# A change to a kernel

A Trainium2 kernel in Tile. Each change is traced through the code before it is run; then its result is given, and at the end why.

## The inputs

From the reference program:

~~~python
D_MODEL = 2048
BATCH = 1
SEQ = 256
DEPTH = 2
N_A = DEPTH // 2
N_B = DEPTH - N_A
EPS = 1e-6
D_FF = 4 * D_MODEL
GLA_HEADS = 4
GLA_DK = (D_MODEL // 2) // GLA_HEADS
GLA_DV = D_MODEL // GLA_HEADS
GLA_GATE_RANK = 16
GLA_GATE_TAU = 16.0
GLA_CHUNK = 64
GLA_QK = GLA_HEADS * GLA_DK
GLA_VV = GLA_HEADS * GLA_DV
GLA_IN = 2 * GLA_QK + 2 * GLA_VV + GLA_GATE_RANK
SWA_HEAD_DIM = 64
SWA_Q_HEADS = D_MODEL // SWA_HEAD_DIM
SWA_KV_HEADS = SWA_Q_HEADS // 8
SWA_GROUP = SWA_Q_HEADS // SWA_KV_HEADS
SWA_WINDOW = 128
SWA_BLOCK = 128
kernel_name = "yoco_gla_swa_sink_hybrid"
_drawn_inputs = setup_inputs
def setup_inputs(seed: int = 0) -> dict:
    key = jax.random.key(seed)
    ks = jax.random.split(key, 20)
    n = jax.random.normal
    f = jnp.float32
    D = D_MODEL
    kvw = SWA_KV_HEADS * SWA_HEAD_DIM
    return {
        "x": n(ks[0], (BATCH, SEQ, D), f),
        "norm_mix": 1.0 + 0.02 * n(ks[1], (DEPTH, D), f),
        "norm_mlp": 1.0 + 0.02 * n(ks[2], (DEPTH, D), f),
        "mlp_w1": n(ks[3], (DEPTH, D, D_FF), f) * D ** -0.5,
        "mlp_w2": n(ks[4], (DEPTH, D_FF, D), f) * D_FF ** -0.5,
        "a_w_in": n(ks[5], (N_A, D, GLA_IN), f) * D ** -0.5,
        "a_w_g2": n(ks[6], (N_A, GLA_GATE_RANK, GLA_QK), f) * GLA_GATE_RANK ** -0.5,
        "a_b_g": 0.1 * n(ks[7], (N_A, GLA_QK), f),
        "a_g_o": 1.0 + 0.02 * n(ks[8], (N_A, GLA_DV), f),
        "a_w_o": n(ks[9], (N_A, GLA_VV, D), f) * GLA_VV ** -0.5,
        "kv_norm": 1.0 + 0.02 * n(ks[10], (D,), f),
        "kv_w_k": n(ks[11], (D, kvw), f) * D ** -0.5,
        "kv_w_v": n(ks[12], (D, kvw), f) * D ** -0.5,
        "kv_g_k": 1.0 + 0.02 * n(ks[13], (SWA_HEAD_DIM,), f),
        "b_w_q": n(ks[14], (N_B, D, SWA_Q_HEADS * SWA_HEAD_DIM), f) * D ** -0.5,
        "b_g_q": 1.0 + 0.02 * n(ks[15], (N_B, SWA_HEAD_DIM), f),
        "b_sinks": 0.5 * n(ks[16], (N_B, SWA_Q_HEADS), f),
        "b_w_o": n(ks[17], (N_B, SWA_Q_HEADS * SWA_HEAD_DIM, D), f) * D ** -0.5,
    }
def setup_inputs(seed=0):
    import zlib
    import numpy as np
    out = dict(_drawn_inputs(seed))
    spreads = {}
    factors = {'a_g_o': 5.132, 'kv_norm': 8.0, 'kv_g_k': 8.0, 'b_g_q': 8.0, 'b_sinks': 34.54}
    for name, (base, spread) in spreads.items():
        noise = np.random.default_rng([zlib.crc32(name.encode()), seed]).standard_normal(out[name].shape)
        drawn = base * np.exp(spread * noise) if base else spread * noise
        out[name] = __import__('jax').numpy.asarray(drawn.astype(out[name].dtype))
    for name, factor in factors.items():
        out[name] = (out[name] * factor).astype(out[name].dtype)
    return out
~~~

## The kernel

This version passes the check below.

~~~python
from contextlib import ExitStack
import concourse.bass as bass
import concourse.tile as tile
from concourse import mybir
from concourse.masks import make_identity
from concourse._compat import with_exitstack
F32 = mybir.dt.float32
F32R = mybir.dt.float32r
I32 = mybir.dt.int32
AF = mybir.ActivationFunctionType
ALU = mybir.AluOpType
AX = mybir.AxisListType
PSUM = bass.MemoryType.PSUM
P = 128
T = 256
NT = T // P
D = 2048
KT = D // P
C = 512
NC4 = D // C
FF = 8192
EPS = 1e-6
H = 4
DK = 256
DV = 512
RANK = 16
TAU = 16.0
GLR0 = 6144
LEVELS = (64, 32, 16, 8, 4, 2, 1)
HD = 64
GRP = 8
NEG = -3.0e38
WS = 3
WHL = 2
WPRI = 100
LV = 2
MX = 2
SQ = (2, 3)
SA = (3, 5)
SB = (7, 9)
SC = (9, 11)
@with_exitstack
def yoco_kernel(ctx: ExitStack, tc: tile.TileContext, x, norm_mix, norm_mlp, mlp_w1, mlp_w2, a_w_in, a_w_g2, a_b_g,
                a_g_o, a_w_o, kv_norm, kv_w_k, kv_w_v, kv_g_k, b_w_q, b_g_q, b_sinks, b_w_o, out):
    nc = tc.nc
    x = x[0]
    out = out[0]
    const = ctx.enter_context(tc.tile_pool(name="const", bufs=1))
    xp = ctx.enter_context(tc.tile_pool(name="xp", bufs=1))
    actp = ctx.enter_context(tc.tile_pool(name="actp", bufs=8))
    wp = ctx.enter_context(tc.tile_pool(name="wp", bufs=2))
    sm = ctx.enter_context(tc.tile_pool(name="sm", bufs=2))
    psA = ctx.enter_context(tc.tile_pool(name="psA", bufs=4, space=PSUM))
    psT = ctx.enter_context(tc.tile_pool(name="psT", bufs=2, space=PSUM))
    psM = ctx.enter_context(tc.tile_pool(name="psM", bufs=2, space=PSUM))
    due, now = {}, [0]
    def later(n, fn):
        due.setdefault(now[0] + n, []).append(fn)
    def tick():
        now[0] += 1
        for fn in due.pop(now[0], ()):
            fn()
    def mm(o, l, r, start=True, stop=True, **kw):
        nc.tensor.matmul(o, lhsT=l, rhs=r, start=start, stop=stop, **kw)
    xn = []
    for c in range(NC4):
        xn.append(actp.tile([P, NT, C], F32, name="xn", tag="ah" if c % 2 else "al"))
        nc.scalar.dma_start(out=xn[c], in_=x[:, c * C:(c + 1) * C].rearrange("(t p) n -> p t n", p=P))
    ident = const.tile([P, P], F32, name="ident")
    make_identity(nc, ident)
    identr = const.tile([P, P], F32R, name="identr")
    nc.vector.tensor_copy(out=identr, in_=ident)
    ones = const.tile([P, P], F32, name="ones")
    nc.gpsimd.memset(ones, 1.0)
    graw = const.tile([80, P], F32, name="graw")
    for i, src in enumerate((norm_mix[0], norm_mlp[0], norm_mix[1], norm_mlp[1], kv_norm)):
        nc.gpsimd.dma_start(out=graw[16 * i:16 * (i + 1), :], in_=src.rearrange("(k p) -> k p", p=P))
    gT = const.tile([P, 80], F32, name="gT")
    gps = psM.tile([P, C], F32, name="gps", tag="ms")
    nc.tensor.transpose(out=gps[:, :80], in_=graw, identity=ident[:80, :80])
    nc.vector.tensor_copy(out=gT, in_=gps[:, :80])
    G_MIX0, G_MLP0, G_MIX1, G_MLP1, G_KV = (16 * i for i in range(5))
    mhalf = const.tile([P, 8], F32, name="mhalf")
    nc.gpsimd.memset(mhalf, -0.5)
    def split_w(parts, step=4):
        ws = wp.tile([P, 4, C], F32, name="ws", tag="ws", bufs=WS)
        wh = wp.tile([P, 4, C], F32R, name="wh", tag="wh", bufs=WHL)
        wl = wp.tile([P, 4, C], F32R, name="wl", tag="wl", bufs=WHL)
        with tc.high_priority(offset=WPRI):
            for k in range(0, 4, step):
                ks = slice(k, k + step)
                o = 0
                for ap in parts:
                    n = ap.shape[1]
                    nc.sync.dma_start(out=ws[:, ks, o:o + n],
                                      in_=ap[k * P:(k + step) * P].rearrange("(k p) n -> p k n", p=P))
                    o += n
                nc.scalar.copy(out=wh[:, ks, :o], in_=ws[:, ks, :o])
                nc.vector.tensor_sub(out=wl[:, ks, :o], in0=ws[:, ks, :o], in1=wh.bitcast(F32)[:, ks, :o])
        return wh, wl
    def piece(w, col, n=C):
        return lambda kq: [w[kq * C:(kq + 1) * C, col:col + n]]
    def gemm_mov(src, act, evac, first=None, step=4):
        accs = []
        def run(kq):
            if kq == 0:
                accs.extend(psA.tile([P, C], F32, name="acc", tag="acc") for _ in range(NT))
                if first:
                    for t in range(NT):
                        first(t, accs[t])
            wh, wl = split_w(src(kq), step)
            ah, al = act[kq]
            for k in range(4):
                for t in range(NT):
                    tt = slice(t * P, (t + 1) * P)
                    st, sp = not first and kq == 0 and k == 0, kq == 3 and k == 3
                    mm(accs[t], ah[:, k, tt], wh[:, k], st, False, skip_group_check=True)
                    mm(accs[t], ah[:, k, tt], wl[:, k], False, False, skip_group_check=True)
                    mm(accs[t], al[:, k, tt], wh[:, k], False, sp, skip_group_check=True)
                if k == 1:
                    tick()
            if kq == 3:
                for t in range(NT):
                    evac(t, accs[t])
            tick()
        return run
    def gemm_sta(src, act, evac, widths=(P, P, P, P), step=4):
        nf = len(widths)
        accs = []
        def run(kq):
            if kq == 0:
                accs.extend(psA.tile([P, 2, T], F32, name="acc", tag="acc") for _ in range((nf + 1) // 2))
            wh, wl = split_w(src(kq), step)
            ah, al = act[kq]
            for k in range(4):
                for f in range(nf):
                    st, sp = kq == 0 and k == 0 and f % 2 == 0, kq == 3 and k == 3
                    o = accs[f // 2][:widths[f], f % 2, :]
                    fs = slice(f * P, f * P + widths[f])
                    mm(o, wh[:, k, fs], ah[:, k], st, False, skip_group_check=True)
                    mm(o, wl[:, k, fs], ah[:, k], False, False, skip_group_check=True)
                    mm(o, wh[:, k, fs], al[:, k], False, sp, skip_group_check=True)
                if k == 1:
                    tick()
            if kq == 3:
                for b, acc in enumerate(accs):
                    evac(b, acc)
            tick()
        return run
    def go_all(run):
        for kq in range(4):
            run(kq)
    def new_act():
        return (actp.tile([P, 4, T], F32R, name="ah", tag="ah"), actp.tile([P, 4, T], F32R, name="al", tag="al"))
    def scaled(act, kt, src, gcol):
        ah, al = act
        nc.scalar.activation(out=ah[:, kt], in_=src, func=AF.Copy, scale=gcol)
        nc.vector.scalar_tensor_tensor(out=al[:, kt], in0=src, scalar=gcol, in1=ah.bitcast(F32)[:, kt], op0=ALU.mult,
                                       op1=ALU.subtract)
    def rsqrt(o, v, src, mul, n):
        nc.vector.tensor_scalar(out=v, in0=src, scalar1=mul, scalar2=EPS, op0=ALU.mult, op1=ALU.add)
        nc.gpsimd.tensor_tensor(out=o, in0=v, in1=mhalf[:, :n], op=ALU.pow)
    def new_ss():
        return sm.tile([P, 2, T], F32, name="ss", tag="ss")
    def add_ss(ss, xt, init):
        if init:
            nc.gpsimd.tensor_mul(out=ss, in0=xt, in1=xt)
            return
        sq = sm.tile([P, 2, T], F32, name="sq", tag="sq")
        nc.gpsimd.tensor_mul(out=sq, in0=xt, in1=xt)
        nc.gpsimd.tensor_add(out=ss, in0=ss, in1=sq)
    def rstd_of(r, ss):
        ps = psM.tile([P, C], F32, name="rps", tag="ms")
        for t in range(NT):
            for j in range(2):
                mm(ps[:, t:t + 1], ss[:, j, t * P:(t + 1) * P], ones[:, 0:1], j == 0, j == 1)
        v = sm.tile([P, NT], F32, name="rv", tag="rv")
        rsqrt(r, v, ps[:, :NT], 1.0 / D, NT)
    def along(rb, r):
        ps = psM.tile([P, C], F32, name="rps", tag="ms")
        for t in range(NT):
            rw = sm.tile([P, P], F32, name="rw", tag="rw")
            nc.vector.tensor_scalar(out=rw, in0=ones, scalar1=r[:, t:t + 1], scalar2=None, op0=ALU.mult)
            mm(ps[:, t * P:(t + 1) * P], rw, ident)
        nc.scalar.copy(out=rb, in_=ps[:, :T])
    def twice(rb):
        return rb.rearrange("p (o n) -> p o n", o=1).broadcast_to([P, 2, T])
    xt = [xp.tile([P, 4, T], F32, name=f"xt{c}") for c in range(NC4)]
    ssq = sm.tile([P, NT, NC4], F32, name="ssq", tag="ssq", bufs=1)
    act0 = []
    for c in range(NC4):
        act0.append(new_act())
        for kk in range(2):
            tp = psT.tile([P, 2, T], F32, name="tp", tag="tp")
            for k in range(2):
                for t in range(NT):
                    kt = 2 * kk + k
                    nc.tensor.transpose(out=tp[:, k, t * P:(t + 1) * P], in_=xn[c][:, t, kt * P:(kt + 1) * P],
                                        identity=ident)
            for k in range(2):
                kt = 2 * kk + k
                scaled(act0[c], kt, tp[:, k], gT[:, G_MIX0 + c * 4 + kt:G_MIX0 + c * 4 + kt + 1])
            nc.vector.tensor_copy(out=xt[c][:, 2 * kk:2 * kk + 2], in_=tp)
    for c in range(NC4):
        for t in range(NT):
            junk = sm.tile([P, C], F32, name="junk", tag="junk", bufs=1)
            nc.scalar.activation(out=junk, in_=xn[c][:, t], func=AF.Square, accum_out=ssq[:, t, c:c + 1])
    sst = sm.tile([P, NT], F32, name="sst", tag="sst", bufs=1)
    nc.vector.tensor_reduce(out=sst, in_=ssq, axis=AX.X, op=ALU.add)
    rstd = sm.tile([P, NT], F32, name="rstd", tag="rstd")
    rsqrt(rstd, sst, sst, 1.0 / D, NT)
    rb = sm.tile([P, T], F32, name="rb", tag="rb")
    later(6, lambda: along(rb, rstd))
    rb2 = twice(rb)
    ga = ExitStack()
    gp = ga.enter_context(tc.tile_pool(name="gp", bufs=1))
    g2 = ga.enter_context(tc.tile_pool(name="g2", bufs=2))
    cum = gp.tile([P, P], F32, name="cum")
    nc.gpsimd.memset(cum, 1.0 / TAU)
    nc.gpsimd.affine_select(out=cum, in_=cum, compare_op=ALU.is_ge, fill=0.0, base=0, pattern=[[1, P]],
                            channel_multiplier=-1)
    masks = {}
    for s in LEVELS:
        nb = P // (2 * s)
        m = gp.tile([P, nb, s], F32, name=f"mask{s}")
        nc.gpsimd.memset(m, 1.0)
        nc.gpsimd.affine_select(out=m, in_=m, compare_op=ALU.is_ge, fill=0.0, base=0, pattern=[[-2 * s, nb], [0, s]],
                                channel_multiplier=1)
        nc.gpsimd.affine_select(out=m, in_=m, compare_op=ALU.is_ge, fill=0.0, base=s - 1,
                                pattern=[[2 * s, nb], [0, s]], channel_multiplier=-1)
        masks[s] = m
    go = gp.tile([P, DV], F32, name="go")
    nc.gpsimd.dma_start(out=go, in_=a_g_o[0].rearrange("(o n) -> o n", o=1).broadcast_to([P, DV]))
    wg2 = gp.tile([P, 1024], F32, name="wg2")
    nc.gpsimd.dma_start(out=wg2[96:112, :], in_=a_w_g2[0])
    nc.gpsimd.dma_start(out=wg2[112:113, :], in_=a_b_g)
    zin = gp.tile([P, T], F32, name="zin")
    nc.gpsimd.memset(zin[96:128, :], 1.0)
    def evac_glr(b, acc):
        nc.vector.tensor_mul(out=zin[96:112, :], in0=acc[96:112, 0, :], in1=rb[96:112, :])
    la = [actp.tile([P, 1024], F32, name="la", tag="ah") for _ in range(NT)]
    bT, qT, kTt = ([actp.tile([P, 4, NT, P], F32, name=n, tag=tag) for _ in range(2)]
                   for n, tag in (("bT", "ah"), ("qT", "al"), ("kTt", "al")))
    AT = gp.tile([P, 3, H, P], F32, name="AT")
    nc.gpsimd.memset(AT, 0.0)
    def gate(t, hh):
        cs = slice(hh * C, (hh + 1) * C)
        zp = psM.tile([P, C], F32, name="zp", tag="ms")
        mm(zp, zin[96:113, t * P:(t + 1) * P], wg2[96:113, cs])
        e = g2.tile([P, C], F32, name="e", tag="e")
        nc.scalar.activation(out=e, in_=zp, func=AF.Abs)
        nc.scalar.activation(out=e, in_=e, func=AF.Exp, scale=-1.0)
        nc.scalar.activation(out=e, in_=e, func=AF.Ln, bias=1.0)
        nc.vector.scalar_tensor_tensor(out=la[t][:, cs], in0=zp, scalar=0.0, in1=e, op0=ALU.min, op1=ALU.subtract)
    def cumsum(c2):
        bp = psM.tile([P, 2, NT, P], F32, name="bp", tag="ms")
        for j in range(2):
            for t in range(NT):
                mm(bp[:, j, t, :], la[t][:, (2 * c2 + j) * P:(2 * c2 + j + 1) * P], cum)
        nc.scalar.copy(out=bT[c2 // 2][:, 2 * (c2 % 2):2 * (c2 % 2) + 2], in_=bp)
    def level(s, hp):
        nb = P // (2 * s)
        def v(a):
            return a[hp].rearrange("p c t (b n) -> p (c t b) n", n=2 * s)
        m = g2.tile([P, 4, NT, P], F32, name="mlev", tag="mlev")
        mv = m.rearrange("p c t (b n) -> p (c t b) n", n=2 * s)
        b, q, k = v(bT), v(qT), v(kTt)
        n = 4 * NT * nb
        ref = b[:, :, s - 1:s].broadcast_to([P, n, s])
        nc.vector.tensor_sub(out=mv[:, :, s:], in0=b[:, :, s:], in1=ref)
        if s > 1:
            nc.gpsimd.tensor_sub(out=mv[:, :, :s], in0=ref, in1=b[:, :, :s])
            nc.scalar.activation(out=m, in_=m, func=AF.Exp)
            nc.gpsimd.tensor_mul(out=mv[:, :, :s], in0=mv[:, :, :s], in1=k[:, :, :s])
        else:
            nc.scalar.activation(out=mv[:, :, s:], in_=mv[:, :, s:], func=AF.Exp)
            nc.gpsimd.tensor_copy(out=mv[:, :, :s], in_=k[:, :, :s])
        nc.vector.tensor_mul(out=mv[:, :, s:], in0=mv[:, :, s:], in1=q[:, :, s:])
        later(LV, lambda: level_gram(s, hp, m))
    def level_gram(s, hp, m):
        nb = P // (2 * s)
        gp_ = psM.tile([P, NT, 2, nb, s], F32, name="gram", tag="ms")
        for t in range(NT):
            for h in range(2):
                for d in range(2):
                    rhs = m[:, 2 * h + d, t, :].rearrange("p (b n) -> p b n", n=2 * s)[:, :, s:]
                    mm(gp_[:, t, h], m[:, 2 * h + d, t, :], rhs, d == 0, d == 1)
        for t in range(NT):
            dst = AT[:, t, 2 * hp:2 * hp + 2, :].rearrange("p h (b n) -> p h b n", n=2 * s)[:, :, :, s:]
            mk = masks[s].rearrange("p (o b) n -> p o b n", o=1).broadcast_to([P, 2, nb, s]).bitcast(I32)
            nc.vector.copy_predicated(out=dst, mask=mk, data=gp_[:, t])
    def diag(hp):
        gp_ = psM.tile([P, NT, 2, P], F32, name="gram", tag="ms")
        for t in range(NT):
            for h in range(2):
                for d in range(2):
                    mm(gp_[:, t, h], kTt[hp][:, 2 * h + d, t], qT[hp][:, 2 * h + d, t], d == 0, d == 1)
        mk = ident.rearrange("p (o n) -> p o n", o=1).broadcast_to([P, 2, P]).bitcast(I32)
        for t in range(NT):
            nc.vector.copy_predicated(out=AT[:, t, 2 * hp:2 * hp + 2], mask=mk, data=gp_[:, t])
    def cross(hp):
        b, q, k = bT[hp], qT[hp], kTt[hp]
        m = g2.tile([P, 4, NT, P], F32, name="mlev", tag="mlev")
        ref = b[:, :, 0, P - 1:P].broadcast_to([P, 4, P])
        nc.vector.tensor_sub(out=m[:, :, 0], in0=ref, in1=b[:, :, 0])
        nc.scalar.activation(out=m[:, :, 0], in_=m[:, :, 0], func=AF.Exp)
        nc.scalar.activation(out=m[:, :, 1], in_=b[:, :, 1], func=AF.Exp)
        nc.gpsimd.tensor_mul(out=m[:, :, 0], in0=m[:, :, 0], in1=k[:, :, 0])
        nc.vector.tensor_mul(out=m[:, :, 1], in0=m[:, :, 1], in1=q[:, :, 1])
        def gram():
            gp_ = psM.tile([P, 2, P], F32, name="gram", tag="ms")
            for h in range(2):
                for d in range(2):
                    mm(gp_[:, h], m[:, 2 * h + d, 0], m[:, 2 * h + d, 1], d == 0, d == 1)
            nc.scalar.copy(out=AT[:, 2, 2 * hp:2 * hp + 2], in_=gp_)
        later(LV, gram)
    w_in = a_w_in[0]
    go_all(gemm_sta(piece(w_in, GLR0 - 96, 112), act0, evac_glr, widths=(112,), step=1))
    for hh in range(2):
        for t in range(NT):
            later(1 + 2 * hh + t, lambda t=t, hh=hh: gate(t, hh))
    for c2 in range(4):
        later(8 + c2, lambda c2=c2: cumsum(c2))
    for c in range(2):
        def evac_k(b, acc, c=c):
            o = kTt[c][:, 2 * b:2 * b + 2].rearrange("p c t n -> p c (t n)")
            nc.vector.tensor_mul(out=o, in0=acc, in1=rb2)
        def evac_q(b, acc, c=c):
            o = qT[c][:, 2 * b:2 * b + 2].rearrange("p c t n -> p c (t n)")
            nc.vector.scalar_tensor_tensor(out=o, in0=acc, scalar=DK ** -0.5, in1=rb2, op0=ALU.mult, op1=ALU.mult)
        go_all(gemm_sta(piece(w_in, 1024 + c * C), act0, evac_k))
        go_all(gemm_sta(piece(w_in, c * C), act0, evac_q))
        later(2, lambda c=c: diag(c))
        for i, s in enumerate(LEVELS):
            later(1 + 2 * i, lambda s=s, c=c: level(s, c))
        later(1 + 2 * len(LEVELS), lambda c=c: cross(c))
    vs, gs = {}, {}
    def mix(h, t, act):
        op = psM.tile([P, DV], F32, name="op", tag="ms")
        if t == 0:
            mm(op, AT[:, 0, h], vs[h, 0])
        else:
            mm(op, AT[:, 2, h], vs[h, 0], True, False)
            mm(op, AT[:, 1, h], vs[h, 1], False, True)
        junk = sm.tile([P, C], F32, name="junk", tag="junk", bufs=1)
        ov = sm.tile([P, 2], F32, name="ov", tag="ov")
        nc.scalar.activation(out=junk, in_=op, func=AF.Square, accum_out=ov[:, 0:1])
        rsqrt(ov[:, 1:2], ov[:, 0:1], ov[:, 0:1], 1.0 / DV, 1)
        og = g2.tile([P, DV], F32, name="og", tag="og")
        nc.vector.scalar_tensor_tensor(out=og, in0=op, scalar=ov[:, 1:2], in1=gs[h, t], op0=ALU.mult, op1=ALU.mult)
        oh = g2.tile([P, DV], F32R, name="oh", tag="oh")
        ol = g2.tile([P, DV], F32R, name="ol", tag="ol")
        nc.scalar.copy(out=oh, in_=og)
        nc.gpsimd.tensor_sub(out=ol, in0=og, in1=oh.bitcast(F32))
        def flip():
            tt = slice(t * P, (t + 1) * P)
            for src, dst in ((oh, act[0]), (ol, act[1])):
                tp = psT.tile([P, 4, P], F32R, name="tp", tag="tp")
                for k in range(4):
                    nc.tensor.transpose(out=tp[:, k, :], in_=src[:, k * P:(k + 1) * P], identity=identr)
                nc.scalar.copy(out=dst[:, :, tt], in_=tp.bitcast(F32))
        later(MX, flip)
    acto = [None] * H
    def mix_head(h, t):
        if t == 0:
            acto[h] = new_act()
        mix(h, t, acto[h])
    for h in range(H):
        def evac_v(t, acc, h=h):
            v = g2.tile([P, DV], F32, name="v", tag="v", bufs=4)
            nc.scalar.activation(out=v, in_=acc, func=AF.Copy, scale=rstd[:, t:t + 1])
            vs[h, t] = v
        def evac_r(t, acc, h=h):
            g = g2.tile([P, DV], F32, name="g", tag="g", bufs=4)
            nc.scalar.activation(out=g, in_=acc, func=AF.Silu, scale=rstd[:, t:t + 1])
            nc.gpsimd.tensor_mul(out=g, in0=g, in1=go)
            gs[h, t] = g
        go_all(gemm_mov(piece(w_in, 2048 + h * C), act0, evac_v))
        go_all(gemm_mov(piece(w_in, 4096 + h * C), act0, evac_r))
        for t in range(NT):
            later(2 + t, lambda h=h, t=t: mix_head(h, t))
    def finish(ss, acts, gains, c, b):
        add_ss(ss, xt[c][:, 2 * b:2 * b + 2], c == 0 and b == 0)
        for a, g in zip(acts, gains):
            if b == 0:
                a.append(new_act())
            for kt in range(2 * b, 2 * b + 2):
                scaled(a[c], kt, xt[c][:, kt], gT[:, g + c * 4 + kt:g + c * 4 + kt + 1])
    def residual(w, act, gains):
        ss = new_ss()
        acts = [[] for _ in gains]
        def gemm(c):
            def evac(b, acc):
                xs = xt[c][:, 2 * b:2 * b + 2]
                nc.vector.tensor_add(out=xs, in0=acc, in1=xs)
                finish(ss, acts, gains, c, b)
            return gemm_sta(piece(w, c * C), act, evac)
        runs = [gemm(c) for c in range(NC4)]
        for c, kq in ((0, 0), (0, 1), (0, 2), (1, 0), (1, 1), (1, 2)):
            runs[c](kq)
        assert not due
        for c, kq in ((0, 3), (1, 3)):
            runs[c](kq)
        for c in (2, 3):
            go_all(runs[c])
        return acts, ss
    (actm,), ss = residual(a_w_o[0], acto, (G_MLP0,))
    ga.close()
    def mlp(w1, w2, act, ss, gains):
        mx = ExitStack()
        mp = mx.enter_context(tc.tile_pool(name="mp", bufs=2))
        r = sm.tile([P, NT], F32, name="rstd", tag="rstd")
        rb = sm.tile([P, T], F32, name="rb", tag="rb")
        later(2, lambda: rstd_of(r, ss))
        later(4, lambda: along(rb, r))
        rb2 = twice(rb)
        nss = new_ss() if gains else None
        acts = [[] for _ in gains]
        ys = {}
        for g in range(4):
            us = []
            for c in range(NC4):
                u = new_act()
                us.append(u)
                def evac_u(b, acc, u=u):
                    ah, al = u
                    bs = slice(2 * b, 2 * b + 2)
                    m = mp.tile([P, 2, T], F32, name="m", tag="m")
                    m2 = mp.tile([P, 2, T], F32, name="m2", tag="m2")
                    nc.scalar.activation(out=m, in_=acc, func=AF.Relu)
                    nc.gpsimd.tensor_mul(out=m, in0=m, in1=rb2)
                    nc.scalar.activation(out=ah[:, bs], in_=m, func=AF.Square)
                    nc.gpsimd.tensor_mul(out=m2, in0=m, in1=m)
                    nc.vector.tensor_sub(out=al[:, bs], in0=m2, in1=ah.bitcast(F32)[:, bs])
                go_all(gemm_sta(piece(w1, g * D + c * C), act, evac_u))
            for c in range(NC4):
                if gains:
                    def evac_x(b, acc, c=c):
                        xs = xt[c][:, 2 * b:2 * b + 2]
                        nc.vector.tensor_add(out=xs, in0=acc, in1=xs)
                        if g == 3:
                            finish(nss, acts, gains, c, b)
                    go_all(gemm_sta(piece(w2[g * D:(g + 1) * D], c * C), us, evac_x))
                else:
                    def add_x(t, acc, c=c):
                        for k in range(4):
                            mm(acc[:, k * P:(k + 1) * P], xt[c][:, k, t * P:(t + 1) * P], ident, k == 0, False,
                               skip_group_check=True)
                    def evac_y(t, acc, c=c):
                        if g == 0:
                            ys[c, t] = mp.tile([P, C], F32, name="y", tag="y", bufs=8)
                            nc.scalar.copy(out=ys[c, t], in_=acc)
                            return
                        nc.vector.tensor_add(out=ys[c, t], in0=acc, in1=ys[c, t])
                        if g == 3:
                            nc.sync.dma_start(out=out[t * P:(t + 1) * P, c * C:(c + 1) * C], in_=ys[c, t])
                    go_all(gemm_mov(piece(w2[g * D:(g + 1) * D], c * C), us, evac_y, add_x if g == 0 else None))
        mx.close()
        return acts, nss
    (actk, actq), ss = mlp(mlp_w1[0], mlp_w2[0], actm, ss, (G_KV, G_MIX1))
    rstd = sm.tile([P, NT], F32, name="rstd", tag="rstd")
    later(2, lambda: rstd_of(rstd, ss))
    sa = ExitStack()
    sp = sa.enter_context(tc.tile_pool(name="sp", bufs=1))
    s2 = sa.enter_context(tc.tile_pool(name="s2", bufs=2))
    own = sp.tile([P, P], F32, name="own")
    nc.gpsimd.memset(own, 1.0)
    nc.gpsimd.affine_select(out=own, in_=own, compare_op=ALU.is_ge, fill=0.0, base=0, pattern=[[-1, P]],
                            channel_multiplier=1)
    bias0 = sp.tile([P, P], F32, name="bias0")
    nc.gpsimd.memset(bias0, 0.0)
    nc.gpsimd.affine_select(out=bias0, in_=bias0, compare_op=ALU.is_ge, fill=NEG, base=0, pattern=[[-1, P]],
                            channel_multiplier=1)
    ownT = sp.tile([P, P], F32, name="ownT")
    nc.gpsimd.memset(ownT, 1.0)
    nc.gpsimd.affine_select(out=ownT, in_=ownT, compare_op=ALU.is_ge, fill=0.0, base=0, pattern=[[1, P]],
                            channel_multiplier=-1)
    prevT = sp.tile([P, P], F32, name="prevT")
    nc.gpsimd.tensor_sub(out=prevT, in0=ones, in1=ownT)
    sink = sp.tile([P, 32], F32, name="sink")
    nc.gpsimd.dma_start(out=sink, in_=b_sinks.broadcast_to([P, 32]))
    gk = sp.tile([P, 2, HD], F32, name="gk")
    nc.gpsimd.dma_start(out=gk[:, 0], in_=kv_g_k.rearrange("(o n) -> o n", o=1).broadcast_to([P, HD]))
    nc.gpsimd.dma_start(out=gk[:, 1], in_=b_g_q.broadcast_to([P, HD]))
    gkq = sp.tile([P, 1, HD], F32, name="gkq")
    nc.vector.scalar_tensor_tensor(out=gkq[:, 0], in0=gk[:, 0], scalar=HD ** -0.5, in1=gk[:, 1], op0=ALU.mult,
                                   op1=ALU.mult)
    def rows(m, n):
        return m.rearrange("p (o n) -> p o n", o=1).broadcast_to([P, n, P])
    kh = sp.tile([P, 4, NT, P], F32R, name="kh")
    kl = sp.tile([P, 4, NT, P], F32R, name="kl")
    vv = sp.tile([P, NT, 4, HD], F32, name="vv")
    def head_norm(acc, n, t):
        sq = s2.tile([P, n, HD], F32, name="hsq", tag="hsq", bufs=1)
        nc.scalar.activation(out=sq, in_=acc, func=AF.Square, scale=rstd[:, t:t + 1])
        hv = s2.tile([P, 2, 8], F32, name="hv", tag="hv")
        nc.vector.tensor_reduce(out=hv[:, 0, :n], in_=sq, axis=AX.X, op=ALU.add)
        rsqrt(hv[:, 1, :n], hv[:, 0, :n], hv[:, 0, :n], 1.0 / HD, n)
        return hv[:, 1:2, :n].rearrange("p o n -> p n o").broadcast_to([P, n, HD])
    def flip(src, n, dst):
        for i in range(0, n, 4):
            tp = psT.tile([P, 4, P], F32R, name="tp", tag="tp")
            for j in range(4):
                nc.tensor.transpose(out=tp[:, j, :], in_=src(i + j), identity=identr)
            nc.scalar.copy(out=dst(i), in_=tp.bitcast(F32))
    def evac_kv(t, acc):
        a = acc.rearrange("p (h d) -> p h d", d=HD)
        rq = head_norm(a[:, 0:4], 4, t)
        kn = s2.tile([P, 4, 1, HD], F32, name="kn", tag="kn")
        nc.vector.scalar_tensor_tensor(out=kn[:, :, 0], in0=a[:, 0:4], scalar=rstd[:, t:t + 1], in1=rq, op0=ALU.mult,
                                       op1=ALU.mult)
        nc.scalar.activation(out=vv[:, t], in_=a[:, 4:8], func=AF.Copy, scale=rstd[:, t:t + 1])
        nc.vector.tensor_mul(out=kn[:, :, 0], in0=kn[:, :, 0], in1=gkq.broadcast_to([P, 4, HD]))
        khl = s2.tile([P, 2, 4, 2, HD], F32R, name="khl", tag="qhl")
        kn2 = kn.broadcast_to([P, 4, 2, HD])
        nc.scalar.copy(out=khl[:, 0], in_=kn2)
        nc.vector.tensor_sub(out=khl[:, 1], in0=kn2, in1=khl.bitcast(F32)[:, 0])
        later(2 + t, lambda: flip(lambda i: khl[:, i // 4, i % 4].rearrange("p a d -> p (a d)"), 8,
                                  lambda i: (kh, kl)[i // 4][:, :, t]))
    go_all(gemm_mov(lambda kq: [kv_w_k[kq * C:(kq + 1) * C, :], kv_w_v[kq * C:(kq + 1) * C, :]], actk, evac_kv))
    acta = [None] * 4
    qTs = {}
    def evac_q2(g):
        def evac(t, acc):
            a = acc.rearrange("p (h d) -> p h d", d=HD)
            rq = head_norm(a, 8, t)
            qn = s2.tile([P, 8, HD], F32, name="qn", tag="qn")
            nc.vector.scalar_tensor_tensor(out=qn, in0=a, scalar=rstd[:, t:t + 1], in1=rq, op0=ALU.mult, op1=ALU.mult)
            qhl = s2.tile([P, 8, 2, HD], F32R, name="qhl", tag="qhl")
            nc.scalar.copy(out=qhl[:, :, 0], in_=qn)
            nc.gpsimd.tensor_sub(out=qhl[:, :, 1], in0=qn, in1=qhl.bitcast(F32)[:, :, 0])
            q = s2.tile([P, 8, P], F32R, name="qTt", tag="qTt")
            later(SQ[t], lambda: flip(lambda i: qhl[:, i].rearrange("p a d -> p (a d)"), 8, lambda i: q[:, i:i + 4]))
            qTs[g, t] = q
        return evac
    def scores(g, t, sc):
        q = qTs[g, t]
        n = 4 if t == 0 else 2
        for i in range(0, 8, n):
            ps = psM.tile([P, n, t + 1, P], F32, name="sps", tag="ms")
            for j in range(n):
                o = ps[:, j].rearrange("p w n -> p (w n)")
                for kk, (st, sp_) in ((kh, (True, False)), (kl, (False, True))):
                    mm(o, q[:, i + j], kk[:, g, :t + 1].rearrange("p w n -> p (w n)"), st, sp_)
            d = sc[:, i:i + n]
            if t == 0:
                nc.vector.tensor_add(out=d, in0=ps[:, :, 0], in1=rows(bias0, n))
            else:
                nc.scalar.copy(out=d, in_=ps[:, :, 0])
                nc.vector.copy_predicated(out=d, mask=rows(own, n).bitcast(I32), data=ps[:, :, 1])
    def softmax(g, t, sc):
        sk = sink[:, 8 * g:8 * g + 8]
        st = s2.tile([P, 4, 8], F32, name="st", tag="st")
        nmx, es, su, rd = (st[:, i] for i in range(4))
        nc.vector.tensor_reduce(out=nmx, in_=sc, axis=AX.X, op=ALU.max)
        nc.vector.tensor_max(out=nmx, in0=nmx, in1=sk)
        nc.vector.tensor_sub(out=es, in0=sk, in1=nmx)
        nc.vector.tensor_scalar(out=nmx, in0=nmx, scalar1=-1.0, scalar2=None, op0=ALU.mult)
        nc.scalar.activation(out=es, in_=es, func=AF.Exp)
        for h in range(8):
            nc.scalar.activation(out=sc[:, h], in_=sc[:, h], func=AF.Exp, bias=nmx[:, h:h + 1],
                                 accum_out=su[:, h:h + 1])
        nc.vector.tensor_add(out=rd, in0=su, in1=es)
        nc.vector.reciprocal(out=rd, in_=rd)
        nc.gpsimd.tensor_mul(out=sc, in0=sc, in1=st[:, 3].rearrange("p (b o) -> p b o", o=1).broadcast_to([P, 8, P]))
    def masked(t, sc):
        scp = sc.rearrange("p (a f) n -> p f a n", f=2)
        pos = []
        for f in range(2):
            tp = psT.tile([P, 4, P], F32, name="tp", tag="tp")
            for p in range(4):
                nc.tensor.transpose(out=tp[:, p, :], in_=scp[:, f, p], identity=ident)
            po = s2.tile([P, 4, P], F32, name="po", tag="po")
            if t == 0:
                nc.scalar.copy(out=po, in_=tp)
                pos.append(((po, 0),))
            else:
                pv = s2.tile([P, 4, P], F32, name="pv", tag="pv")
                for o, m in ((po, ownT), (pv, prevT)):
                    nc.vector.tensor_mul(out=o, in0=tp, in1=rows(m, 4))
                pos.append(((po, 1), (pv, 0)))
        return pos
    def weighted(g, t, pos):
        if acta[g] is None:
            acta[g] = new_act()
        ah, al = acta[g]
        ops = psM.tile([P, 4, P], F32, name="ops", tag="ms")
        for f in range(2):
            for i, (p, w) in enumerate(pos[f]):
                mm(ops[f * HD:(f + 1) * HD], vv[:, w, g], p, i == 0, i == t)
        tt = slice(t * P, (t + 1) * P)
        nc.scalar.copy(out=ah[:, :, tt], in_=ops)
        nc.vector.tensor_sub(out=al[:, :, tt], in0=ops, in1=ah.bitcast(F32)[:, :, tt])
    def attend(g):
        sc, pos = {}, {}
        def a(t):
            sc[t] = s2.tile([P, 8, P], F32, name="sc", tag="sc")
            scores(g, t, sc[t])
            softmax(g, t, sc[t])
        def b(t):
            pos[t] = masked(t, sc[t])
        for t in range(NT):
            later(SA[t], lambda t=t: a(t))
            later(SB[t], lambda t=t: b(t))
            later(SC[t], lambda t=t: weighted(g, t, pos[t]))
    for g in range(4):
        go_all(gemm_mov(piece(b_w_q[0], g * C), actq, evac_q2(g)))
        attend(g)
    (actm,), ss = residual(b_w_o[0], acta, (G_MLP1,))
    sa.close()
    mlp(mlp_w1[1], mlp_w2[1], actm, ss, ())
_INS = ["x", "norm_mix", "norm_mlp", "mlp_w1", "mlp_w2", "a_w_in", "a_w_g2", "a_b_g", "a_g_o", "a_w_o", "kv_norm",
        "kv_w_k", "kv_w_v", "kv_g_k", "b_w_q", "b_g_q", "b_sinks", "b_w_o"]
_OUTS = [((1, 256, 2048), "float32")]
def kernel(**inputs):
    import numpy as _np
    import concourse.bacc as _bacc
    import concourse.tile as _tile
    from concourse import mybir as _mybir
    from concourse.bass_utils import run_bass_kernel_spmd as _run
    nc = _bacc.Bacc("TRN2", target_bir_lowering=False, num_devices=1)
    arrays, args = {}, []
    for name in _INS:
        a = _np.ascontiguousarray(inputs[name])
        arrays[f"in_{name}_dram"] = a
        args.append(nc.dram_tensor(f"in_{name}_dram", a.shape, _mybir.dt.from_np(a.dtype), kind="ExternalInput").ap())
    for i, (shape, dtype) in enumerate(_OUTS):
        dt = _mybir.dt.from_np(_np.dtype(dtype))
        args.append(nc.dram_tensor(f"out_{i}_dram", shape, dt, kind="ExternalOutput").ap())
    with _tile.TileContext(nc) as tc:
        yoco_kernel(tc, *args)
    r = _run(nc, [arrays], core_ids=[0])
    got = tuple(r.results[0][f"out_{i}_dram"] for i in range(len(_OUTS)))
    return got[0]
~~~

## The check

Each version is built for the chip and then run in the instruction-level simulator with its race detector on. The run must end, and the outputs must be finite and agree with the reference within bounds. A version can fail by a data race, a semaphore race, a deadlock, NaN or inf, wrong values, a read of memory that it has not written, or a refusal by the build. The simulator fills memory that was never written with NaN and refuses most reads of bytes that still belong to an earlier tile. Tile gives a tile its slot at its first write; tiles of one tag take their slots in the order in which the code first writes them, while other ready work may be reordered; a deadlock over slots is found when the kernel is built.

## Change 1, to the kernel above

~~~diff
--- before.py
+++ after.py
@@ -33,6 +33,7 @@
 WS = 3
 WHL = 2
 WPRI = 100
+SPL = 2
 LV = 2
 MX = 2
 SQ = (2, 3)
@@ -62,10 +63,6 @@
             fn()
     def mm(o, l, r, start=True, stop=True, **kw):
         nc.tensor.matmul(o, lhsT=l, rhs=r, start=start, stop=stop, **kw)
-    xn = []
-    for c in range(NC4):
-        xn.append(actp.tile([P, NT, C], F32, name="xn", tag="ah" if c % 2 else "al"))
-        nc.scalar.dma_start(out=xn[c], in_=x[:, c * C:(c + 1) * C].rearrange("(t p) n -> p t n", p=P))
     ident = const.tile([P, P], F32, name="ident")
     make_identity(nc, ident)
     identr = const.tile([P, P], F32R, name="identr")
@@ -73,13 +70,14 @@
     ones = const.tile([P, P], F32, name="ones")
     nc.gpsimd.memset(ones, 1.0)
     graw = const.tile([80, P], F32, name="graw")
-    for i, src in enumerate((norm_mix[0], norm_mlp[0], norm_mix[1], norm_mlp[1], kv_norm)):
-        nc.gpsimd.dma_start(out=graw[16 * i:16 * (i + 1), :], in_=src.rearrange("(k p) -> k p", p=P))
+    nc.scalar.dma_start(out=graw[0:32, :], in_=norm_mix.rearrange("l (k p) -> (l k) p", p=P))
+    nc.scalar.dma_start(out=graw[32:64, :], in_=norm_mlp.rearrange("l (k p) -> (l k) p", p=P))
+    nc.scalar.dma_start(out=graw[64:80, :], in_=kv_norm.rearrange("(k p) -> k p", p=P))
     gT = const.tile([P, 80], F32, name="gT")
     gps = psM.tile([P, C], F32, name="gps", tag="ms")
     nc.tensor.transpose(out=gps[:, :80], in_=graw, identity=ident[:80, :80])
     nc.vector.tensor_copy(out=gT, in_=gps[:, :80])
-    G_MIX0, G_MLP0, G_MIX1, G_MLP1, G_KV = (16 * i for i in range(5))
+    G_MIX0, G_MIX1, G_MLP0, G_MLP1, G_KV = (16 * i for i in range(5))
     mhalf = const.tile([P, 8], F32, name="mhalf")
     nc.gpsimd.memset(mhalf, -0.5)
     def split_w(parts, step=4):
@@ -95,8 +93,10 @@
                     nc.sync.dma_start(out=ws[:, ks, o:o + n],
                                       in_=ap[k * P:(k + step) * P].rearrange("(k p) n -> p k n", p=P))
                     o += n
-                nc.scalar.copy(out=wh[:, ks, :o], in_=ws[:, ks, :o])
-                nc.vector.tensor_sub(out=wl[:, ks, :o], in0=ws[:, ks, :o], in1=wh.bitcast(F32)[:, ks, :o])
+                for j in range(k, k + step, min(step, SPL)):
+                    js = slice(j, j + min(step, SPL))
+                    nc.scalar.copy(out=wh[:, js, :o], in_=ws[:, js, :o])
+                    nc.vector.tensor_sub(out=wl[:, js, :o], in0=ws[:, js, :o], in1=wh.bitcast(F32)[:, js, :o])
         return wh, wl
     def piece(w, col, n=C):
         return lambda kq: [w[kq * C:(kq + 1) * C, col:col + n]]
@@ -188,30 +188,32 @@
     xt = [xp.tile([P, 4, T], F32, name=f"xt{c}") for c in range(NC4)]
     ssq = sm.tile([P, NT, NC4], F32, name="ssq", tag="ssq", bufs=1)
     act0 = []
-    for c in range(NC4):
+    def load_x(c):
+        xn = actp.tile([P, NT, C], F32, name="xn", tag="ah" if c % 2 else "al")
+        nc.sync.dma_start(out=xn, in_=x[:, c * C:(c + 1) * C].rearrange("(t p) n -> p t n", p=P))
         act0.append(new_act())
         for kk in range(2):
             tp = psT.tile([P, 2, T], F32, name="tp", tag="tp")
             for k in range(2):
                 for t in range(NT):
                     kt = 2 * kk + k
-                    nc.tensor.transpose(out=tp[:, k, t * P:(t + 1) * P], in_=xn[c][:, t, kt * P:(kt + 1) * P],
+                    nc.tensor.transpose(out=tp[:, k, t * P:(t + 1) * P], in_=xn[:, t, kt * P:(kt + 1) * P],
                                         identity=ident)
             for k in range(2):
                 kt = 2 * kk + k
                 scaled(act0[c], kt, tp[:, k], gT[:, G_MIX0 + c * 4 + kt:G_MIX0 + c * 4 + kt + 1])
             nc.vector.tensor_copy(out=xt[c][:, 2 * kk:2 * kk + 2], in_=tp)
-    for c in range(NC4):
         for t in range(NT):
             junk = sm.tile([P, C], F32, name="junk", tag="junk", bufs=1)
-            nc.scalar.activation(out=junk, in_=xn[c][:, t], func=AF.Square, accum_out=ssq[:, t, c:c + 1])
-    sst = sm.tile([P, NT], F32, name="sst", tag="sst", bufs=1)
-    nc.vector.tensor_reduce(out=sst, in_=ssq, axis=AX.X, op=ALU.add)
+            nc.scalar.activation(out=junk, in_=xn[:, t], func=AF.Square, accum_out=ssq[:, t, c:c + 1])
     rstd = sm.tile([P, NT], F32, name="rstd", tag="rstd")
-    rsqrt(rstd, sst, sst, 1.0 / D, NT)
     rb = sm.tile([P, T], F32, name="rb", tag="rb")
-    later(6, lambda: along(rb, rstd))
     rb2 = twice(rb)
+    def rstd_x():
+        sst = sm.tile([P, NT], F32, name="sst", tag="sst", bufs=1)
+        nc.vector.tensor_reduce(out=sst, in_=ssq, axis=AX.X, op=ALU.add)
+        rsqrt(rstd, sst, sst, 1.0 / D, NT)
+        later(1, lambda: along(rb, rstd))
     ga = ExitStack()
     gp = ga.enter_context(tc.tile_pool(name="gp", bufs=1))
     g2 = ga.enter_context(tc.tile_pool(name="g2", bufs=2))
@@ -315,25 +317,38 @@
             nc.scalar.copy(out=AT[:, 2, 2 * hp:2 * hp + 2], in_=gp_)
         later(LV, gram)
     w_in = a_w_in[0]
-    go_all(gemm_sta(piece(w_in, GLR0 - 96, 112), act0, evac_glr, widths=(112,), step=1))
+    def gemm_k(c, step=4):
+        def evac_k(b, acc):
+            o = kTt[c][:, 2 * b:2 * b + 2].rearrange("p c t n -> p c (t n)")
+            nc.vector.tensor_mul(out=o, in0=acc, in1=rb2)
+        return gemm_sta(piece(w_in, 1024 + c * C), act0, evac_k, step=step)
+    def gemm_q(c):
+        def evac_q(b, acc):
+            o = qT[c][:, 2 * b:2 * b + 2].rearrange("p c t n -> p c (t n)")
+            nc.vector.scalar_tensor_tensor(out=o, in0=acc, scalar=DK ** -0.5, in1=rb2, op0=ALU.mult, op1=ALU.mult)
+        return gemm_sta(piece(w_in, c * C), act0, evac_q)
+    def levels(hp):
+        later(2, lambda: diag(hp))
+        for i, s in enumerate(LEVELS):
+            later(1 + 2 * i, lambda s=s: level(s, hp))
+        later(1 + 2 * len(LEVELS), lambda: cross(hp))
+    run = gemm_k(0, step=1)
+    for c in range(NC4):
+        load_x(c)
+        if c == NC4 - 1:
+            later(1, rstd_x)
+        run(c)
+    go_all(gemm_sta(piece(w_in, GLR0 - 96, 112), act0, evac_glr, widths=(112,)))
     for hh in range(2):
         for t in range(NT):
             later(1 + 2 * hh + t, lambda t=t, hh=hh: gate(t, hh))
     for c2 in range(4):
-        later(8 + c2, lambda c2=c2: cumsum(c2))
-    for c in range(2):
-        def evac_k(b, acc, c=c):
-            o = kTt[c][:, 2 * b:2 * b + 2].rearrange("p c t n -> p c (t n)")
-            nc.vector.tensor_mul(out=o, in0=acc, in1=rb2)
-        def evac_q(b, acc, c=c):
-            o = qT[c][:, 2 * b:2 * b + 2].rearrange("p c t n -> p c (t n)")
-            nc.vector.scalar_tensor_tensor(out=o, in0=acc, scalar=DK ** -0.5, in1=rb2, op0=ALU.mult, op1=ALU.mult)
-        go_all(gemm_sta(piece(w_in, 1024 + c * C), act0, evac_k))
-        go_all(gemm_sta(piece(w_in, c * C), act0, evac_q))
-        later(2, lambda c=c: diag(c))
-        for i, s in enumerate(LEVELS):
-            later(1 + 2 * i, lambda s=s, c=c: level(s, c))
-        later(1 + 2 * len(LEVELS), lambda c=c: cross(c))
+        later(7 + c2 + c2 // 2, lambda c2=c2: cumsum(c2))
+    go_all(gemm_q(0))
+    levels(0)
+    go_all(gemm_k(1))
+    go_all(gemm_q(1))
+    levels(1)
     vs, gs = {}, {}
     def mix(h, t, act):
         op = psM.tile([P, DV], F32, name="op", tag="ms")
~~~

### Trace

1. Hunks in the diff's order.
 - `SPL = 2`: a new constant, read in `split_w`.
 - The `xn` list with its four scalar-queue loads goes away.
 - `graw`: five gpsimd loads become three scalar-queue loads; rows are regrouped, and `G_MIX1` and `G_MLP0` change places.
 - `split_w`: the copy into `wh` and the subtract into `wl` go in pieces of `min(step, SPL)`.
 - `load_x(c)`: loads `xn` on sync, transposes, scales, copies into `xt[c]`, and fills `ssq[:, :, c]`. Touches tags `ah`, `al`, `tp`, `junk`.
 - `rstd_x`: the reduce and `rsqrt` move into a function, which itself does `later(1, lambda: along(rb, rstd))`. The line `later(6, lambda: along(rb, rstd))` is removed.
 - The GEMM order: `gemm_k(0, step=1)` is now first, interleaved with `load_x`; then the gate GEMM, `gemm_q(0)`, `levels(0)`, `gemm_k(1)`, `gemm_q(1)`, `levels(1)`. `cumsum` delays change from 8, 9, 10, 11 to 7, 8, 10, 11.

2. `graw` rows. Do the gain columns still match?
 - `norm_mix.rearrange("l (k p) -> (l k) p", p=P)` on [2, 2048] gives 32 rows: layer 0 in rows 0 to 15, layer 1 in 16 to 31. `norm_mlp` fills 32 to 63 and `kv_norm` 64 to 79.
 - `G_MIX0, G_MIX1, G_MLP0, G_MLP1, G_KV` are 0, 16, 32, 48, 64. They agree with the rows, and all 80 rows are written before the transpose.
 - Users go by name: `G_MIX0` in `load_x`, `(G_MLP0,)`, `(G_KV, G_MIX1)`, `(G_MLP1,)`. No literal is left behind.

3. `split_w` pieces. Is any part of `wh` or `wl` left out?
 - step=4: k is 0; `range(0, 4, 2)` gives j = 0 and 2, with slices 0:2 and 2:4. All four k rows are covered.
 - step=1: k = 0 to 3; `range(k, k + 1, 1)` gives one j, slice k:k+1. Covered.
 - `ws[:, js]` lies in what the DMA of `ks` wrote, so each read follows its load. The operands are the old ones, only shorter.

4. `load_x` and slots. Tags `ah` and `al` have 8 slots each, of 4 KiB per partition.
 - First writes on `al`: xn0, al0, al1, xn2, al2, al3, six in all. On `ah`: ah0, xn1, ah1, ah2, xn3, ah3, six.
 - `al` then takes `kTt[0]` (7), `qT[0]` (8), and `kTt[1]` and `qT[1]` (9, 10). The last two take the slots of xn0 and xn2, whose final readers are the Square activations in `load_x`. Those wait on nothing later.
 - `ah` takes two `la` (7, 8) and two `bT` (9, 10), which reuse xn1 and xn3. No cycle shows.
 - PSUM: `tp` has two banks, and `acc` has four, of which `gemm_k(0)` uses two. `run(c)` for c = 0 reads `act[0]`, and `act0` holds that entry by then, since `load_x(0)` has appended it. For c = 3 `act0` has four entries.

5. `ssq`. `load_x(c)` writes `ssq[:, t, c:c + 1]` for t = 0, 1, so after c = 3 all eight columns are written. `rstd_x` is queued after `load_x(3)`, so the reduce finds a full tile.

6. Who writes `rb`, and when, before the first `evac_k`? The only writer is `nc.scalar.copy(out=rb, in_=ps[:, :T])` in `along`. The readers are `evac_k` through `rb2`, `evac_q`, and `evac_glr`. The ticks need counting.
 - `run(kq)` calls `tick()` inside the k loop under `if k == 1`, then, if kq == 3, calls `evac(b, acc)` for each accumulator, and only after that calls the closing `tick()`. That is two ticks per call.
 - Start with now = 0, since no earlier line ticks. c = 0: `run(0)` brings now to 2. c = 1: 4. c = 2: 6. Nothing is due at any of these.
 - c = 3: `load_x(3)`; then `later(1, rstd_x)` files `rstd_x` under 0 + 6 + 1 = 7.
 - `run(3)`: k = 0 issues its matmuls; k = 1 issues its own and then ticks, so now is 7 and `rstd_x` runs. It writes `sst` and `rstd`, and its `later(1, ...)` files `along` under 8.
 - k = 2 and k = 3 issue matmuls and do not tick. Then `if kq == 3:` runs `evac(0, acc)` and `evac(1, acc)` with now still 7.
 - `evac_k` issues `nc.vector.tensor_mul(out=o, in0=acc, in1=rb2)` for b = 0 and b = 1. The closing `tick()` follows, now is 8, and `along` issues its first write to `rb`.

7. Does anything rescue that order?
 - `due.pop(now[0], ())` in `tick` takes the list for the current number only. An entry filed under 8 while 7 is being served cannot run at 7.
 - The old numbers, for comparison: `along` was due at 6, while the first evacuation came in the gate GEMM at kq = 3, after tick 7. The write then preceded the read in code. Now the write is one tick after it.
 - `rb` is declared in `sm` by `sm.tile(...)`, but no line writes it earlier. `rb2 = twice(rb)` is only a view.
 - Could Tile move `along` ahead of the multiply? Its dependencies come from the order in which accesses are traced. The multiply is traced first as a read, so the later copy into `rb` is ordered after it as write after read, and is never a source for it.
 - Both multiplies, over all 128 partitions and 256 columns, therefore read a tile with no earlier write. A slot is given only at the first write, so at that read the tile has none of its own.

8. Remaining places, briefly.
 - `evac_glr` and `evac_q` for c = 0 and 1, and `evac_k` for c = 1, come after tick 8, so `rb` is written for them.
 - `gate` at 1 to 4 ticks after the gate GEMM, then `cumsum` at 7, 8, 10, 11. `gemm_q(0)` uses eight ticks, so cumsum 0 and 1 have run when `levels(0)` is called; its first `level` is one tick further. `levels(1)` comes 16 ticks later, after cumsum 2 and 3 have run.
 - `diag(0)` at 2 reads `kTt[0]` and `qT[0]`, both evacuated by then.

9. Weighing. The gain rows, the split pieces, the slots and the later schedule hold. The tick arithmetic does not: the first `evac_k` pair reads `rb` at tick 7, and `along` writes it at tick 8. This is fixed in the code order, so no schedule avoids it. The forecast is a read of memory that was never written, met at the evacuation of `gemm_k(0)`. NaN in `kTt[0]` would be only its consequence, were the read let through.

Verdict before the run: it reads memory that it has not written, or goes out of bounds (chance of passing: 3 in 100).

### Result

The version read memory that it had not written, or went out of bounds.

~~~text
RuntimeError: Attempt to read data for sbuf tensor rb_104 (id: 18) accessed memory that's uninitialized
~~~

## Trying a fix

Step 6 of the trace already found this fault. The message's `rb_104` (id: 18) is the tile `rb`, and the read is likely the first `evac_k` multiply at tick 7. A repair has to file `along` one tick earlier.

~~~diff
--- before.py
+++ after.py
@@ -337,5 +337,5 @@
         load_x(c)
         if c == NC4 - 1:
-            later(1, rstd_x)
+            rstd_x()
         run(c)
     go_all(gemm_sta(piece(w_in, GLR0 - 96, 112), act0, evac_glr, widths=(112,)))
~~~

Called at now = 6, after `load_x(3)`, `rstd_x` files `along` under 7. The tick at k == 1 of `run(3)` serves it before either `evac_k`, so `rb` is written first. `ssq` is already full. `along` takes its `ms` bank after `gps`, within two. Later tick numbers stay: cumsum at 23, 24, 26, 27 and levels from 25. A second, hidden fault is the remaining risk, judged small. Chance of passing: 90 in 100.

The patched version passed the check.

The run confirms that `rb` is now written before its first read; the patched version was not run on a chip. The patch cures the fault and gives up only the one-tick deferral of `rstd_x`. "has to file `along` one tick earlier" is too strict: `along(rb, rstd)` called directly inside `rstd_x`, in place of `later(1, ...)`, would also write `rb` at tick 7, before the evacuations (not run).

## Why change 1 failed

Dependencies follow the traced order, so a tile's first write has to be traced before its first read; here the tick count fixes that order. The tick count is read from the code, and the two runs bear it out. In the earlier passing kernel `later(6, ...)` kept it, firing before the first evacuation.

A chip would be harmed (not run): `kTt[0]` would be scaled by whatever bytes `rb` held, not by the rows' `rstd` values.

The trace in hindsight. The forecast was right. Step 6 decided it by its tick count, and step 7 closed the escapes, including a reordering by Tile; both hold when recounted.

Step 8 also recounts: the gate GEMM ends at 16, the cumsums fall at 23, 24, 26 and 27, and `levels(0)` is called at 24. The failing run alone did not settle the doubts over gain rows and split pieces; the patched version leaves those lines as they are and passes.

To carry over. When a change reorders GEMMs, changes a `later` delay, or has a deferred function defer another, count ticks up to the first read of what the deferred function writes, and check that the write is traced before that read, also where both fall within one `run`.
